# A change to a kernel

A Trainium2 kernel in Tile. Each change is traced through the code before it is run; then its result is given, and at the end why.

## The inputs

From the reference program:

~~~python
D_MODEL = 1024
BATCH = 1
SEQ = 1024
DEPTH = 1
CHUNK = 64
MIX_WIDTH = D_MODEL
ATT_WIDTH = MIX_WIDTH // 2
GMLP_WIDTH = MIX_WIDTH - ATT_WIDTH
ATT_HEAD_DIM = 64
ATT_VDIM = 2 * ATT_HEAD_DIM
ATT_HEADS = ATT_WIDTH // ATT_VDIM
Q_BLOCK = 128
GMLP_BLOCK = 128
GMLP_GROUPS = 4
GMLP_GROUP_DIM = GMLP_WIDTH // GMLP_GROUPS
IN_WIDTH = 3 * ATT_WIDTH + 2 * GMLP_WIDTH
PEER_HEADS = 8
PEER_KEYS = 128
PEER_EXPERTS = PEER_KEYS * PEER_KEYS
PEER_TOPK = 16
PEER_QDIM = 256
PEER_HALF = PEER_QDIM // 2
PEER_TOKEN_BLOCK = 128
EPS = 1e-6
kernel_name = 'hybrid_diffattn_gmlp_peer_block'
_drawn_inputs = setup_inputs
def setup_inputs(seed: int = 0) -> dict:
    key = jax.random.key(seed)
    ks = jax.random.split(key, 20)
    f32 = jnp.float32
    nrm = lambda k, shp, sc: jax.random.normal(k, shp, f32) * sc
    return {
        'x': nrm(ks[0], (BATCH, SEQ, D_MODEL), 1.0),
        'w_in': nrm(ks[1], (DEPTH, D_MODEL, IN_WIDTH), D_MODEL ** -0.5),
        'lam_q1': nrm(ks[2], (DEPTH, ATT_HEAD_DIM), 0.1),
        'lam_k1': nrm(ks[3], (DEPTH, ATT_HEAD_DIM), 0.1),
        'lam_q2': nrm(ks[4], (DEPTH, ATT_HEAD_DIM), 0.1),
        'lam_k2': nrm(ks[5], (DEPTH, ATT_HEAD_DIM), 0.1),
        'g_subln': 1.0 + nrm(ks[6], (DEPTH, ATT_VDIM), 0.02),
        'w_s': nrm(ks[7], (DEPTH, GMLP_GROUPS, GMLP_BLOCK, GMLP_BLOCK), GMLP_BLOCK ** -0.5),
        'b_s': 1.0 + nrm(ks[8], (DEPTH, GMLP_GROUPS, GMLP_BLOCK), 0.02),
        'g_gv': 1.0 + nrm(ks[9], (DEPTH, GMLP_WIDTH), 0.02),
        'g_gout': 1.0 + nrm(ks[10], (DEPTH, GMLP_WIDTH), 0.02),
        'w_out': nrm(ks[11], (DEPTH, MIX_WIDTH, D_MODEL), MIX_WIDTH ** -0.5),
        'g_mix': 1.0 + nrm(ks[12], (DEPTH, D_MODEL), 0.02),
        'g_ffn': 1.0 + nrm(ks[13], (DEPTH, D_MODEL), 0.02),
        'peer_wq': nrm(ks[14], (DEPTH, D_MODEL, PEER_HEADS * PEER_QDIM), D_MODEL ** -0.5),
        'peer_keys': nrm(ks[15], (DEPTH, PEER_HEADS, 2, PEER_KEYS, PEER_HALF), PEER_HALF ** -0.5),
        'peer_wu': nrm(ks[16], (DEPTH, PEER_EXPERTS, D_MODEL), D_MODEL ** -0.5),
        'peer_wv': nrm(ks[17], (DEPTH, PEER_EXPERTS, D_MODEL), PEER_HEADS ** -0.5),
        'g_final': 1.0 + nrm(ks[18], (D_MODEL,), 0.02),
    }
def setup_inputs(seed=0):
    import zlib
    import numpy as np
    out = dict(_drawn_inputs(seed))
    spreads = {}
    factors = {'g_subln': 10.582,
     'b_s': 26.703,
     'g_gv': 21.018,
     'g_gout': 8.636,
     'g_ffn': 8.732,
     'g_final': 8.42}
    for name, (base, spread) in spreads.items():
        noise = np.random.default_rng([zlib.crc32(name.encode()), seed]).standard_normal(out[name].shape)
        drawn = base * np.exp(spread * noise) if base else spread * noise
        out[name] = __import__('jax').numpy.asarray(drawn.astype(out[name].dtype))
    for name, factor in factors.items():
        out[name] = (out[name] * factor).astype(out[name].dtype)
    return out
~~~

## The kernel

This version passes the check below. Parts that the changes do not touch are left out, as marked.

~~~python
from contextlib import ExitStack
import concourse.bass as bass
import concourse.tile as tile
from concourse import mybir
from concourse.masks import make_identity
F32 = mybir.dt.float32
F32R = mybir.dt.float32r
BF16 = mybir.dt.bfloat16
I32 = mybir.dt.int32
U32 = mybir.dt.uint32
AF = mybir.ActivationFunctionType
ALU = mybir.AluOpType
AX = mybir.AxisListType
PSUM = bass.MemoryType.PSUM
DRAM = bass.MemoryType.DRAM
P = 128
D = 1024
NT = 1024
NB = NT // P
DC = D // P
HD = 64
NH = 4
PH = 8
K = 16
NPAIR = PH * K
EPS = 1e-6
SLOPES = [2.0 ** (-8.0 * (h + 1) / NH) for h in range(NH)]
LAM_INIT = 0.2
NEG = -1e30
PASSES = [[0, 1], [2, 3], [4, 5], [6, 7]]
PW = 2
GATHER = [0, 1, 6, 7]
DENSE = [2, 3, 4, 5]
ND = len(DENSE)
TD = ND * P
TB = 16
NTB = TD // TB
GRP = 4
FRONT_POOL = 1.0
DENSE_POOL = 0.33
WS = 3
# ... lines 42 to 44 left out
PLAN = "A0:34 A0:01g2 B0 Y0 D0 S0 X T0 u0 A1:34201 A2:20134 M1 B1 Y1 D1 S1 A3:01234 B2 M2 T1 Y2 M3 D2 B3 S2 T2 G1 Y3 Z G2 D3 S3 T3"
SEQ = "d u1 v0 v1 u6 v6 u7 v7"
GAT = 5
GAT2 = 3
X4 = 2
UG = {3: 3, 4: 2}
WP = 3
MIXED = "v1 u6 v6 u7 v7"
OH2 = "pq"
OH1 = "da"
TCK = dict(schedule_with_timeline_sim=True)
def peer_block(tc, d):
    nc = tc.nc
    dve, act, pe, pool, sp = nc.vector, nc.scalar, nc.tensor, nc.gpsimd, nc.sync
    with ExitStack() as ctx:
        E = ctx.enter_context
        cp = E(tc.tile_pool(name="consts", bufs=1))
        dram = E(tc.tile_pool(name="scratch", bufs=1, space=DRAM))
        smg = E(tc.tile_pool(name="smallg", bufs=2))
        gat = E(tc.tile_pool(name="gather", bufs=GAT))
        gxn = E(tc.tile_pool(name="gxn", bufs=1))
        sel = E(tc.tile_pool(name="sel", bufs=6))
        accp = E(tc.tile_pool(name="accp", bufs=4, space=PSUM))
        smp = E(tc.tile_pool(name="smp", bufs=3, space=PSUM))
        vpsp = E(tc.tile_pool(name="vpsp", bufs=1, space=PSUM))
        def col(pool_, name, n):
            t = pool_.tile([P, n], F32, name="c_" + name)
            sp.dma_start(t, d[name])
            return t
        def row(pool_, name, n):
            t = pool_.tile([P, n], F32, name="r_" + name)
            sp.dma_start(t, d[name].partition_broadcast(P))
            return t
        ident = cp.tile([P, P], F32, name="ident")
        make_identity(nc, ident)
        gffn = col(cp, "g_ffn", DC)
        lo_n = {}
        def lo_eng(kind, share):
            n = lo_n[kind] = lo_n.get(kind, 0) + 1
            return pool if int(n * share) != int((n - 1) * share) else dve
        def rsqrt(ms, n, inv, name, sm):
            v = sm.tile([P, 8], F32, name=name + "_v", tag="rs_v")[:, :n]
            y = sm.tile([P, 8], F32, name=name + "_y", tag="rs_y")[:, :n]
            t = sm.tile([P, 8], F32, name=name + "_t", tag="rs_t")[:, :n]
            dve.tensor_scalar(v, ms, inv, EPS, ALU.mult, ALU.add)
            dve.tensor_scalar(t.bitcast(I32), v.bitcast(I32), 1, None, ALU.logical_shift_right)
            dve.tensor_scalar(y.bitcast(I32), t.bitcast(I32), -1, 0x5F3759DF, ALU.mult, ALU.add)
            for _ in range(3):
                dve.scalar_tensor_tensor(t, y, -0.5, y, op0=ALU.mult, op1=ALU.mult)
                dve.tensor_tensor(t, t, v, ALU.mult)
                dve.scalar_tensor_tensor(y, t, 1.5, y, op0=ALU.add, op1=ALU.mult)
            return y
        def transpose_split(src, sc, hi, lo, i, pp, tag, name, qs=(0, 1)):
            ts_ = slice(i * P, (i + 1) * P)
            for n, q in enumerate(qs):
                pt = pp.tile([P, 512], F32, name=f"{name}p{q}", tag=tag)
                for j in range(4):
                    pe.transpose(pt[:, j * P:(j + 1) * P], src[:, (n * 4 + j) * P:(n * 4 + j + 1) * P], ident)
                for j in range(4):
                    c = q * 4 + j
                    pj = pt[:, j * P:(j + 1) * P]
                    act.activation(hi[:, c, ts_], pj, AF.Copy, scale=sc[:, c:c + 1])
                    if lo is None:
                        continue
                    dve.scalar_tensor_tensor(lo[:, c, ts_], pj, sc[:, c:c + 1], hi[:, c, ts_],
                                             op0=ALU.mult, op1=ALU.subtract)
        x1_d = [dram.tile([P, D], F32, name=f"x1_{b}") for b in range(NB)]
        gd = dram.tile([P, NTB, P, TB], F32, name="gd")
        sel_t = {}
        rs2_t = {}
        def front():
            fs = ExitStack()
            E2 = fs.enter_context
            kv = E2(tc.tile_pool(name="kv", bufs=1))
            sm = E2(tc.tile_pool(name="small", bufs=4))
            tpool = E2(tc.tile_pool(name="tp", bufs=2))
            wp = E2(tc.tile_pool(name="wp", bufs=WP))
            f1 = E2(tc.tile_pool(name="f1", bufs=1))
            f2 = E2(tc.tile_pool(name="f2", bufs=2))
            f4 = E2(tc.tile_pool(name="f4", bufs=X4))
            gmix = col(kv, "g_mix", DC)
            gsub = col(kv, "g_subln", 1)
            ggout = col(kv, "g_gout", 4)
            bsT = col(kv, "b_s", 4)
            ggv_r = row(kv, "g_gv", 512)
            wsT = kv.tile([P, 4, P], F32, name="wsT")
            sp.dma_start(wsT, d["w_s"])
            pool.affine_select(out=wsT, in_=wsT, compare_op=ALU.is_ge, fill=0.0, base=0,
                               pattern=[[0, 4], [1, P]], channel_multiplier=-1)
            wo_sc = kv.tile([P, DC], F32, name="wo_sc")
            dve.tensor_scalar(wo_sc[:, 0:4], gsub[:, 0:1].to_broadcast([P, 4]), 1.0 - LAM_INIT, None, ALU.mult)
            dve.tensor_copy(wo_sc[:, 4:8], ggout)
            base_i = gat.tile([P, NT], I32, name="base_i", tag="gat")
            base = kv.tile([P, NT], F32, name="base")
# ... lines 139 to 142 left out
            io_i = kv.tile([P, K], I32, name="io_i")
            iota16 = kv.tile([P, K], BF16, name="iota16")
            pool.iota(io_i, pattern=[[1, K]], base=0, channel_multiplier=0)
            dve.tensor_copy(iota16, io_i)
            lamv = gat.tile([P, 4 * HD], F32, name="lamv", tag="gat")
            sp.dma_start(lamv, d["lam"].partition_broadcast(P))
            lj = kv.tile([P, HD], F32, name="lj")
            ls = kv.tile([P, 2], F32, name="ls")
# ... lines 151 to 153 left out
            le = kv.tile([P, 2], F32, name="le")
            act.activation(le, ls, AF.Exp)
            neglam = kv.tile([P, 1], F32, name="neglam")
            dve.scalar_tensor_tensor(neglam, le[:, 1:2], -LAM_INIT, le[:, 0:1], op0=ALU.add, op1=ALU.subtract)
            att = ExitStack()
            a1 = att.enter_context(tc.tile_pool(name="a1", bufs=1))
            a2 = att.enter_context(tc.tile_pool(name="a2", bufs=2))
            a4 = att.enter_context(tc.tile_pool(name="a4", bufs=4))
            kT = a1.tile([P, NH, NT], F32, name="kT")
            vv = [a1.tile([P, 512], F32, name=f"v{b}") for b in range(NB)]
            wss = ExitStack()
            ws = wss.enter_context(tc.tile_pool(name="ws", bufs=WS))
            wsl = wss.enter_context(tc.tile_pool(name="wsl", bufs=1))
            S = {}
            def split_w(src, name):
                hi = ws.tile([P, 512], F32R, name=name + "h", tag="wh")
                lo = ws.tile([P, 512], F32R, name=name + "l", tag="wl")
                act.activation(hi, src, AF.Copy)
                lo_eng("w", FRONT_POOL).tensor_tensor(lo, src, hi, ALU.subtract)
                return hi, lo
            def pieces(src, name, whole):
                for q in range(DC // 2):
                    wr = wp.tile([P, 2, 512], F32, name=f"{name}_{q}", tag="wraw")
                    sp.dma_start(wr, src(q))
                    for j in range(2):
                        w = wr[:, j, :]
                        yield (q * 2 + j, (w, None) if whole else split_w(w, f"{name}_{q}_{j}"))
            def mm(ps, s_, m_, first, last, **kw):
                ops = [(0, 0)] if s_[1] is None else [(0, 0), (0, 1), (1, 0)]
                for n, (i, j) in enumerate(ops):
                    pe.matmul(ps, s_[i], m_[j], start=first and n == 0, stop=last and n == len(ops) - 1, **kw)
            def pair(name, stage):
                if stage[1] != "0":
                    return tpool.tile([P, DC, PW * P], F32, name=name, tag="t"), None
                return [q.tile([P, DC, PW * P], F32R, name=name + x, tag="t") for q, x in ((tpool, "h"), (wsl, "l"))]
            def cut(T, *ix):
                return [t if t is None else t[ix] for t in T]
            def at(i):
                return slice(i * P, (i + 1) * P)
            def project(T, src, name, blocks):
                ps = [accp.tile([P, 512], F32, name=f"{name}_{b}", tag="acc") for b in blocks]
                for dc, w in pieces(src, name, T[1] is None):
                    for i in range(len(blocks)):
                        mm(ps[i], cut(T, slice(None), dc, at(i)), w, dc == 0, dc == DC - 1)
                return ps
            def rms4(src, name, scale=None):
                m4 = sm.tile([P, 4], F32, name=name + "m", tag="m4")
                jk = f2.tile([P, D], BF16, name=name + "j", tag="jk", bufs=1)
                for g in range(4):
                    gs = slice(g * P, (g + 1) * P)
                    act.activation(jk[:, gs], src[:, gs], AF.Square, accum_out=m4[:, g:g + 1],
                                   scale=1.0 if scale is None else scale[:, g:g + 1])
                return rsqrt(m4, 4, 1.0 / P, name, sm)
            def gmlp(p, pp=smp, tag="smp"):
                for b in PASSES[p]:
                    gate(b, pp, tag)
            def gate(b, pp, tag):
                gv, y = S[4, b], S[3, b]
                r4 = rms4(gv, f"rg{b}")
                for g in range(4):
                    gs = slice(g * P, (g + 1) * P)
                    dve.scalar_tensor_tensor(gv[:, gs], gv[:, gs], r4[:, g:g + 1], ggv_r[:, gs], op0=ALU.mult, op1=ALU.mult)
                pg = pp.tile([P, 512], F32, name=f"pg{b}", tag=tag)
                for g in range(4):
                    gs = slice(g * P, (g + 1) * P)
                    pe.matmul(pg[:, gs], wsT[:, g, :], gv[:, gs], start=True, stop=True)
                for g in range(4):
                    gs = slice(g * P, (g + 1) * P)
                    dve.scalar_tensor_tensor(y[:, gs], pg[:, gs], bsT[:, g:g + 1], y[:, gs], op0=ALU.add, op1=ALU.mult)
                r4b = rms4(y, f"ry{b}")
                for g in range(4):
                    gs = slice(g * P, (g + 1) * P)
                    act.activation(y[:, gs], y[:, gs], AF.Copy, scale=r4b[:, g:g + 1])
            def norm_x(p):
                xT = pair(f"xT{p}", f"A{p}")
                for i, b in enumerate(PASSES[p]):
                    xt = f4.tile([P, D], F32, name=f"x_{b}", tag="x4k")
                    sp.dma_start(xt, d["x"][b * P:(b + 1) * P, :])
                    ms = sm.tile([P, 1], F32, name=f"ms_{b}", tag="ms")
                    jk = f2.tile([P, D], BF16, name=f"jk_{b}", tag="jk", bufs=1)
                    act.activation(jk, xt, AF.Square, accum_out=ms)
                    r = rsqrt(ms, 1, 1.0 / D, f"rx{b}", sm)
                    act.activation(xt, xt, AF.Copy, scale=r)
                    transpose_split(xt, gmix, xT[0], xT[1], i, accp, "acc", f"xT{b}")
                return xT
            def stage_a(p, order):
                blocks = PASSES[p]
                nt = len(blocks) * P
                t0 = blocks[0] * P
                if ("xT", p) not in S:
                    S["xT", p] = norm_x(p)
                xT = S["xT", p]
                def natural(c):
                    ps = project(xT, lambda q: d["w_in"][:, q * 2:q * 2 + 2, c * 512:(c + 1) * 512], f"wi{p}_{c}", blocks)
                    for i, b in enumerate(blocks):
                        if c == 2:
                            act.activation(vv[b], ps[i], AF.Copy)
                        else:
                            t = a2.tile([P, 512], F32, name=f"ug{c}_{b}", tag=f"ug{c}", bufs=UG[c])
                            act.activation(t, ps[i], AF.Gelu_apprx_tanh)
                            S[c, b] = t
                def transposed(c):
                    ps = [accp.tile([P, 512], F32, name=f"qk{p}_{c}_{i}", tag="acc") for i in range(2)]
                    src = lambda q: d["w_in"][:, q * 2:q * 2 + 2, c * 512:(c + 1) * 512]
                    for dc, w in pieces(src, f"wi{p}_{c}", xT[1] is None):
                        for h in range(NH):
                            o_ = ps[h // 2][:, (h % 2) * nt:(h % 2) * nt + nt]
                            mm(o_, cut(w, slice(None), slice(h * P, (h + 1) * P)), cut(xT, slice(None), dc, slice(0, nt)),
                               dc == 0 and h % 2 == 0, dc == DC - 1, skip_group_check=True)
                    if c == 0:
                        S["q", p] = a2.tile([P, NH, PW * P], F32, name=f"qT{p}", tag="qT")
                        for h in range(NH):
                            act.activation(S["q", p][:, h, :nt], ps[h // 2][:, (h % 2) * nt:(h % 2) * nt + nt], AF.Copy,
                                           scale=HD ** -0.5 / SLOPES[h])
                    else:
                        for h in range(0, NH, 2):
                            act.activation(kT[:, h:h + 2, t0:t0 + nt],
                                           ps[h // 2][:, :2 * nt].rearrange("p (a b) -> p a b", a=2), AF.Copy)
                for c in order:
                    if c == "g":
                        gmlp(p, accp, "acc")
                    elif c in "01":
                        transposed(int(c))
                    else:
                        natural(int(c))
            def stage_b(p):
# ... lines 280 to 284 left out
                def scores(b, h):
                    L = (b + 1) * P
                    bi = blocks.index(b)
                    z = sm.tile([P, 2], F32, name=f"z{b}_{h}", tag="z")
                    pm = []
                    for m in range(2):
                        t = a4.tile([P, NT], F32, name=f"t{b}_{h}_{m}", tag="t")
                        nm = sm.tile([P, 2], F32, name=f"nm{b}_{h}_{m}", tag="nm")
                        nq = (L + 511) // 512
                        for q in range(nq):
                            l0, l1 = q * 512, min(L, q * 512 + 512)
                            s_ps = smp.tile([P, 512], F32, name=f"s{b}_{h}_{m}_{q}", tag="smp")
# ... lines 297 to 306 left out
                def values(b, h):
                    L = (b + 1) * P
                    pm, z = pend.pop((b, h))
                    if h == 0:
                        mix[b] = a2.tile([P, 512], F32, name=f"mix{b}", tag="mo")
                        S["iz", b] = sm.tile([P, NH], F32, name=f"iz{b}", tag="iz")
                        S["o", b] = smp.tile([P, 512], F32, name=f"ops{b}", tag="smp")
                    iz, o_ps = S["iz", b], S["o", b]
                    cz = sm.tile([P, 1], F32, name=f"cz{b}_{h}", tag="cz")
# ... lines 316 to 319 left out
                    for k0 in range(0, b + 1, 4):
                        kn = min(4, b + 1 - k0)
                        pt = smp.tile([P, 512], F32, name=f"at{b}_{h}_{k0}", tag="smp")
                        for j in range(kn):
                            pe.transpose(pt[:, j * P:(j + 1) * P], pm[0][:, (k0 + j) * P:(k0 + j + 1) * P], ident)
                        aT = a2.tile([P, 512], F32, name=f"aT{b}_{h}_{k0}", tag="aT")
                        act.activation(aT[:, :kn * P], pt[:, :kn * P], AF.Copy)
                        for j in range(kn):
                            pe.matmul(o_ps[:, h * P:(h + 1) * P], aT[:, j * P:(j + 1) * P],
                                      vv[k0 + j][:, h * P:(h + 1) * P], start=(k0 + j == 0), stop=(k0 + j == b))
                    if h == NH - 1:
                        r4 = rms4(o_ps, f"ro{b}", iz)
                        f = sm.tile([P, NH], F32, name=f"fo{b}", tag="fo")
                        dve.tensor_tensor(f, r4, iz, ALU.mult)
                        for g in range(4):
                            gs = slice(g * P, (g + 1) * P)
                            act.activation(mix[b][:, gs], o_ps[:, gs], AF.Copy, scale=f[:, g:g + 1])
                        transpose_split(mix[b], wo_sc, mT[0], mT[1], blocks.index(b), smp, "smp", f"mT{b}a", (0,))
                scores(*jobs[0])
                for n, j in enumerate(jobs):
                    if n + 1 < len(jobs):
                        scores(*jobs[n + 1])
                    values(*j)
                S["mT", p] = mT
            def stage_y(p):
                mT = S["mT", p]
                for i, b in enumerate(PASSES[p]):
                    transpose_split(S[3, b], wo_sc, mT[0], mT[1], i, smp, "smp", f"mT{b}b", (1,))
            def stage_d(p):
                blocks = PASSES[p]
                x1 = {b: f4.tile([P, D], F32, name=f"x1_{b}", tag="x4k") for b in blocks}
                for b in blocks:
                    sp.dma_start(x1[b], d["x"][b * P:(b + 1) * P, :])
                for hf in range(2):
                    hs = slice(hf * 512, (hf + 1) * 512)
                    ps = project(S["mT", p], lambda q: d["w_out"][:, q * 2:q * 2 + 2, hs], f"wo{p}_{hf}", blocks)
                    for i, b in enumerate(blocks):
                        dve.tensor_tensor(x1[b][:, hs], x1[b][:, hs], ps[i], ALU.add)
                sT = pair(f"sT{p}", f"S{p}")
                for i, b in enumerate(blocks):
                    sp.dma_start(x1_d[b], x1[b])
                    ms = sm.tile([P, 1], F32, name=f"ms2_{b}", tag="ms")
                    jk = f2.tile([P, D], BF16, name=f"jk2_{b}", tag="jk", bufs=1)
                    act.activation(jk, x1[b], AF.Square, accum_out=ms)
                    rs2_t[b] = sel.tile([P, 1], F32, name=f"rs2_{b}", tag="rs2")
                    dve.tensor_copy(rs2_t[b], rsqrt(ms, 1, 1.0 / D, f"rf{b}", sm))
                    act.activation(x1[b], x1[b], AF.Copy, scale=rs2_t[b])
                    pp, tag = (accp, "acc") if p == len(PASSES) - 1 else (smp, "smp")
                    transpose_split(x1[b], gffn, sT[0], sT[1], i, pp, tag, f"sT{b}")
                S["sT", p] = sT
            def stage_s(p):
                blocks = PASSES[p]
                for b in blocks:
                    vi = f2.tile([P, 2, PH, 2, K], F32, name=f"vi{b}", tag="vi")
                    S["vi", b] = (vi[:, 0], vi[:, 1].bitcast(U32))
                T = S["sT", p]
                nt = len(blocks) * P
                def query(c):
                    kt = f2.tile([P, 4, P], F32, name=f"kt{p}_{c}", tag="kt")
                    sp.dma_start(kt, d["keys"][:, c * 4:(c + 1) * 4, :])
                    ps = [accp.tile([P, 512], F32, name=f"pq{p}_{c}_{i}", tag="acc") for i in range(2)]
# ... lines 381 to 385 left out
                    qT = f2.tile([P, 4, PW * P], F32, name=f"sq{p}_{c}", tag="sq")
# ... lines 387 to 389 left out
                def top(c, kt, qT):
                    for i, b in enumerate(blocks):
                        vals, idxs = S["vi", b]
                        ps = accp.tile([P, 512], F32, name=f"ss{b}_{c}", tag="acc")
                        for q in range(4):
                            pe.matmul(ps[:, q * P:(q + 1) * P], qT[:, q, at(i)], kt[:, q, :], start=True, stop=True)
                        for q in range(4):
# ... lines 397 to 399 left out
                            rep = sm.tile([P, P], F32, name=f"rep{b}_{c}_{q}", tag="rep", bufs=2)
# ... lines 401 to 412 left out
            def select(b):
# ... lines 414 to 416 left out
                cand = f1.tile([P, PH, 64], F32, name=f"cand{b}", tag="cand")
# ... lines 418 to 424 left out
                best = f1.tile([P, PH, K], F32, name=f"best{b}", tag="best")
                pos = f1.tile([P, PH, K], U32, name=f"pos{b}", tag="pos")
                for h in range(PH):
# ... lines 428 to 430 left out
                    rep = sm.tile([P, P], F32, name=f"rc{b}_{h}", tag="rep", bufs=2)[:, :64]
# ... lines 432 to 434 left out
                pf, ii, jj, t, m56 = [f1.tile([P, n], BF16, name=f"{x}{b}", tag=x) for x in ("pf", "ii", "jj", "tt", "m56")]
# ... lines 436 to 447 left out
                idb = f1.tile([P, PH, 2, K], BF16, name=f"idb{b}", tag="idb")
                dve.tensor_copy(idb, idxs)
                got = []
                for w, (nm, src) in enumerate((("i", ii), ("j", jj))):
                    oh = f1.tile([P, PH, K, K], BF16, name=f"oh{nm}{b}", tag="oh")
# ... lines 453 to 456 left out
                    if w == 0:
                        r = sel.tile([P, n], F32, name=f"ri{b}", tag="ri")
                    elif b in DENSE:
                        r = sel.tile([P, n], F32, name=f"rj{b}", tag="rj", bufs=ND)
                    else:
                        r = f1.tile([P, n], F32, name=f"rj{b}", tag="rjg")
# ... lines 463 to 466 left out
                g = sel.tile([P, n], F32, name=f"g{b}", tag="g")
# ... lines 468 to 470 left out
                zs = sm.tile([P, PH], F32, name=f"zs{b}", tag="zs")
# ... lines 472 to 477 left out
            def stage_t(p):
                for b in PASSES[p]:
                    select(b)
# ... lines 481 to 497 left out
        def gates(blocks, pp, tag, bufs):
            gs = ExitStack()
            g1 = gs.enter_context(tc.tile_pool(name="g1", bufs=1))
            io_i = g1.tile([P, P], I32, name="dio")
            iota = g1.tile([P, P], F32, name="iota")
            pool.iota(io_i, pattern=[[1, P]], base=0, channel_multiplier=0)
            dve.tensor_copy(iota, io_i)
            for b in blocks:
                bi = DENSE.index(b)
                gT = g1.tile([P, 4, P], F32, name=f"gT{b}", tag="gT", bufs=bufs["gt"])
                for k_, s_ in enumerate(sel_t[b]):
                    pt = pp.tile([P, 512], F32, name=f"gt{b}_{k_}", tag=tag)
# ... lines 510 to 512 left out
                for c in range(P // TB):
                    ci = bi * (P // TB) + c
                    st = g1.tile([P, P, TB], F32, name=f"st{ci}", tag="st", bufs=bufs["st"])
                    for t0 in range(0, TB, 4):
                        t_ = c * TB + t0
                        oh2 = g1.tile([P, 4, P], F32, name=f"oh2_{ci}_{t0}", tag="oh2", bufs=bufs["o2"])
                        oh1 = g1.tile([P, 4, P], F32, name=f"oh1_{ci}_{t0}", tag="oh1", bufs=bufs["o1"])
# ... lines 520 to 544 left out
                        pg = pp.tile([P, 512], F32, name=f"pgg{ci}_{t0}", tag=tag)
# ... lines 546 to 551 left out
        def fetch(b, src, ix, nm):
            k_ = ring[0] % (GAT + GAT2)
            ring[0] += 1
            if f"{src[2]}{b}" in MIXED and k_ >= GAT:
                t = gat2.tile([P, D], F32, name=f"{nm}", tag="gat2")
            else:
                t = gat.tile([P, D], F32, name=f"{nm}", tag="gat")
            pool.indirect_dma_start(out=t, out_offset=None, in_=d[src],
                                    in_offset=bass.IndirectOffsetOnAxis(ap=ix, axis=0))
            return t
        G = {}
        def gather_u(b):
            n = NPAIR
            ef, _, g = sel_t[b]
            idx = gxn.tile([P, n], I32, name=f"idx{b}", tag="idx", bufs=2)
            dve.tensor_copy(idx, ef)
            xn = gxn.tile([P, D], F32, name=f"xn{b}", tag="xn")
            x1 = gat.tile([P, D], F32, name=f"gx1{b}", tag="gat")
            pool.dma_start(x1, x1_d[b])
            gr = gat.tile([P, D], F32, name=f"gr{b}", tag="gat")
            pool.dma_start(gr, d["g_ffn_row"].partition_broadcast(P))
            dve.scalar_tensor_tensor(xn, x1, rs2_t[b], gr, op0=ALU.mult, op1=ALU.mult)
            h = gxn.tile([P, n], F32, name=f"h{b}", tag="h")
# ... lines 575 to 577 left out
            a = gxn.tile([P, n], F32, name=f"a{b}", tag="a")
# ... lines 579 to 581 left out
        def gather_v(b):
            n = NPAIR
            a, idx = G[b]
            y = gxn.tile([P, D], F32, name=f"y{b}", tag="xn")
# ... lines 586 to 589 left out
            ms = smg.tile([P, 2], F32, name=f"msg_{b}", tag="msg")
            jk = gxn.tile([P, D], BF16, name=f"jk3_{b}", tag="jk", bufs=1)
            act.activation(jk, y, AF.Square, accum_out=ms[:, 0:1])
            r = rsqrt(ms[:, 0:1], 1, 1.0 / D, f"rl{b}", smg)
            gf = gat.tile([P, D], F32, name=f"gf{b}", tag="gat")
            pool.dma_start(gf, d["g_final"].partition_broadcast(P))
            dve.scalar_tensor_tensor(y, y, r, gf, op0=ALU.mult, op1=ALU.mult)
            sp.dma_start(d["out"][b * P:(b + 1) * P, :], y)
        def dense():
            fs = ExitStack()
            E2 = fs.enter_context
            d1 = E2(tc.tile_pool(name="d1", bufs=1))
            d2 = E2(tc.tile_pool(name="d2", bufs=2))
            dA = E2(tc.tile_pool(name="dA", bufs=GRP))
            smd = E2(tc.tile_pool(name="smalld", bufs=2))
            xh = d1.tile([P, DC, TD], F32R, name="xh")
            xl = d1.tile([P, DC, TD], F32R, name="xl")
            acc = {}
            for i, b in enumerate(DENSE):
                acc[b] = d1.tile([P, D], F32, name=f"dacc{b}")
                sp.dma_start(acc[b], x1_d[b])
                xs = d2.tile([P, D], F32, name=f"dxs{b}", tag="ur")
                act.activation(xs, acc[b], AF.Copy, scale=rs2_t[b])
                transpose_split(xs, gffn, xh, xl, i, accp, "acc", f"dT{b}")
            def vbuf(x, dt, name):
                return d1.tile([P, GRP, D], dt, name=name, tag="v" + x)
            for gi in range(P // GRP):
                if gi % 2 == 0:
                    gg = [d2.tile([P, NTB // 2, 2 * GRP, TB], F32, name=f"gg{gi}_{i}", tag="gg", bufs=3) for i in range(2)]
                    for i in range(2):
                        sp.dma_start(gg[i], gd[:, i * NTB // 2:(i + 1) * NTB // 2, gi * GRP:(gi + 2) * GRP, :])
                vh, vl = vbuf("h", F32R, f"vh{gi}"), vbuf("l", F32R, f"vl{gi}")
                ah, al = [], []
                for k_ in range(GRP):
                    e = gi * GRP + k_
                    ur = d2.tile([P, D], F32, name=f"ur{e}", tag="ur")
                    sp.dma_start(ur, d["w_uT"][e])
                    uh = d2.tile([P, D], F32R, name=f"uh{e}", tag="uh")
                    ul = d2.tile([P, D], F32R, name=f"ul{e}", tag="ul")
                    act.activation(uh, ur, AF.Copy)
                    lo_eng("d", DENSE_POOL).tensor_tensor(ul, ur, uh, ALU.subtract)
                    hp = accp.tile([P, 512], F32, name=f"hp{e}", tag="acc")
                    for dc in range(DC):
                        ds_ = slice(dc * P, (dc + 1) * P)
                        pe.matmul(hp[:, :TD], uh[:, ds_], xh[:, dc, :], start=(dc == 0), stop=False)
                        pe.matmul(hp[:, :TD], uh[:, ds_], xl[:, dc, :], start=False, stop=False)
                        pe.matmul(hp[:, :TD], ul[:, ds_], xh[:, dc, :], start=False, stop=(dc == DC - 1))
                    ga = d2.tile([P, NTB, TB], F32, name=f"ga{e}", tag="ga")
                    gf = ga.rearrange("p a b -> p (a b)")
                    act.activation(gf, hp[:, :TD], AF.Gelu_apprx_tanh)
                    for i in range(2):
                        gh = ga[:, i * NTB // 2:(i + 1) * NTB // 2, :]
                        dve.tensor_tensor(gh, gh, gg[i][:, :, gi % 2 * GRP + k_, :], ALU.mult)
                    a_h = dA.tile([P, TD], F32R, name=f"ah{e}", tag="ah")
                    a_l = dA.tile([P, TD], F32R, name=f"al{e}", tag="al")
                    act.activation(a_h, gf, AF.Copy)
                    dve.tensor_tensor(a_l, gf, a_h, ALU.subtract)
                    ah.append(a_h)
                    al.append(a_l)
                    vr = d2.tile([P, D], F32, name=f"vr{e}", tag="vr")
                    sp.dma_start(vr, d["w_v"][e * P:(e + 1) * P, :])
                    act.activation(vh[:, k_, :], vr, AF.Copy)
                    lo_eng("d", DENSE_POOL).tensor_tensor(vl[:, k_, :], vr, vh[:, k_, :], ALU.subtract)
                for bi, b in enumerate(DENSE):
                    bs = slice(bi * P, (bi + 1) * P)
                    for hf in range(2):
                        hs = slice(hf * 512, (hf + 1) * 512)
                        op = accp.tile([P, 512], F32, name=f"op{gi}_{b}_{hf}", tag="acc")
                        for k_ in range(GRP):
                            pe.matmul(op, ah[k_][:, bs], vh[:, k_, hs], start=(k_ == 0), stop=False)
                            pe.matmul(op, ah[k_][:, bs], vl[:, k_, hs], start=False, stop=False)
                            pe.matmul(op, al[k_][:, bs], vh[:, k_, hs], start=False, stop=(k_ == GRP - 1))
                        dve.tensor_tensor(acc[b][:, hs], acc[b][:, hs], op, ALU.add)
            gfin = d2.tile([P, D], F32, name="gfin", tag="ur")
            sp.dma_start(gfin, d["g_final"].partition_broadcast(P))
            for b in DENSE:
                ms = smd.tile([P, 1], F32, name=f"ms3_{b}", tag="ms")
                jk = d2.tile([P, D], BF16, name=f"jk3_{b}", tag="ga")
                act.activation(jk, acc[b], AF.Square, accum_out=ms)
                r = rsqrt(ms, 1, 1.0 / D, f"rl{b}", smd)
                dve.scalar_tensor_tensor(acc[b], acc[b], r, gfin, op0=ALU.mult, op1=ALU.mult)
                sp.dma_start(d["out"][b * P:(b + 1) * P, :], acc[b])
            fs.close()
        front()
        gat2 = E(tc.tile_pool(name="gather2", bufs=GAT2))
        for w in SEQ.split():
            if w == "d":
                dense()
            else:
                (gather_u if w[0] == "u" else gather_v)(int(w[1:]))
def _layouts(inputs):
    import numpy as np
    c = np.ascontiguousarray
    def chunked(a):
        return c(a.reshape(-1, P, a.shape[-1]).transpose(1, 0, 2))
# ... lines 685 to 705 left out
def kernel(**inputs):
# ... lines 707 to 713 left out
    for name, a in _layouts(inputs).items():
        arrays[f"in_{name}_dram"] = a
        d[name] = nc.dram_tensor(f"in_{name}_dram", a.shape, _mybir.dt.from_np(a.dtype), kind="ExternalInput").ap()
    d["out"] = nc.dram_tensor("out_0_dram", (NT, D), _mybir.dt.from_np(_np.dtype("float32")), kind="ExternalOutput").ap()
# ... lines 718 to 722 left out
~~~

## The check

Each version is built for the chip and then run in the instruction-level simulator with its race detector on. The run must end, and the outputs must be finite and agree with the reference within bounds. A version can fail by a data race, a semaphore race, a deadlock, NaN or inf, wrong values, a read of memory that it has not written, or a refusal by the build. The simulator fills memory that was never written with NaN and refuses most reads of bytes that still belong to an earlier tile. Tile gives a tile its slot at its first write; tiles of one tag take their slots in the order in which the code first writes them, while other ready work may be reordered; a deadlock over slots is found when the kernel is built.

## Change 1, to the kernel above

~~~diff
--- before.py
+++ after.py
@@ -36,8 +36,8 @@
 TB = 16
 NTB = TD // TB
 GRP = 4
+KEPT = 6
 FRONT_POOL = 1.0
-DENSE_POOL = 0.33
 WS = 3
 G1B = (2, 3)
 G1 = dict(st=1, o1=2, o2=3, gt=1)
@@ -50,7 +50,7 @@
 UG = {3: 3, 4: 2}
 WP = 3
 MIXED = "v1 u6 v6 u7 v7"
-OH2 = "pq"
+OH2 = "d"
 OH1 = "da"
 TCK = dict(schedule_with_timeline_sim=True)
 def peer_block(tc, d):
@@ -64,9 +64,6 @@
         gat = E(tc.tile_pool(name="gather", bufs=GAT))
         gxn = E(tc.tile_pool(name="gxn", bufs=1))
         sel = E(tc.tile_pool(name="sel", bufs=6))
-        accp = E(tc.tile_pool(name="accp", bufs=4, space=PSUM))
-        smp = E(tc.tile_pool(name="smp", bufs=3, space=PSUM))
-        vpsp = E(tc.tile_pool(name="vpsp", bufs=1, space=PSUM))
         def col(pool_, name, n):
             t = pool_.tile([P, n], F32, name="c_" + name)
             sp.dma_start(t, d[name])
@@ -115,6 +112,9 @@
         def front():
             fs = ExitStack()
             E2 = fs.enter_context
+            accp = E2(tc.tile_pool(name="accp", bufs=4, space=PSUM))
+            smp = E2(tc.tile_pool(name="smp", bufs=3, space=PSUM))
+            vpsp = E2(tc.tile_pool(name="vpsp", bufs=1, space=PSUM))
             kv = E2(tc.tile_pool(name="kv", bufs=1))
             sm = E2(tc.tile_pool(name="small", bufs=4))
             tpool = E2(tc.tile_pool(name="tp", bufs=2))
@@ -196,45 +196,50 @@
                     for i in range(len(blocks)):
                         mm(ps[i], cut(T, slice(None), dc, at(i)), w, dc == 0, dc == DC - 1)
                 return ps
-            def rms4(src, name, scale=None):
-                m4 = sm.tile([P, 4], F32, name=name + "m", tag="m4")
+            def rms4(srcs, name, scale=None):
+                n = 4 * len(srcs)
+                m4 = sm.tile([P, 8], F32, name=name + "m", tag="m4")[:, :n]
                 jk = f2.tile([P, D], BF16, name=name + "j", tag="jk", bufs=1)
-                for g in range(4):
-                    gs = slice(g * P, (g + 1) * P)
-                    act.activation(jk[:, gs], src[:, gs], AF.Square, accum_out=m4[:, g:g + 1],
+                for g in range(n):
+                    gs = slice(g % 4 * P, (g % 4 + 1) * P)
+                    act.activation(jk[:, gs], srcs[g // 4][:, gs], AF.Square, accum_out=m4[:, g:g + 1],
                                    scale=1.0 if scale is None else scale[:, g:g + 1])
-                return rsqrt(m4, 4, 1.0 / P, name, sm)
+                return rsqrt(m4, n, 1.0 / P, name, sm)
             def gmlp(p, pp=smp, tag="smp"):
-                for b in PASSES[p]:
-                    gate(b, pp, tag)
-            def gate(b, pp, tag):
-                gv, y = S[4, b], S[3, b]
-                r4 = rms4(gv, f"rg{b}")
-                for g in range(4):
-                    gs = slice(g * P, (g + 1) * P)
-                    dve.scalar_tensor_tensor(gv[:, gs], gv[:, gs], r4[:, g:g + 1], ggv_r[:, gs], op0=ALU.mult, op1=ALU.mult)
-                pg = pp.tile([P, 512], F32, name=f"pg{b}", tag=tag)
-                for g in range(4):
-                    gs = slice(g * P, (g + 1) * P)
-                    pe.matmul(pg[:, gs], wsT[:, g, :], gv[:, gs], start=True, stop=True)
-                for g in range(4):
-                    gs = slice(g * P, (g + 1) * P)
-                    dve.scalar_tensor_tensor(y[:, gs], pg[:, gs], bsT[:, g:g + 1], y[:, gs], op0=ALU.add, op1=ALU.mult)
-                r4b = rms4(y, f"ry{b}")
-                for g in range(4):
-                    gs = slice(g * P, (g + 1) * P)
-                    act.activation(y[:, gs], y[:, gs], AF.Copy, scale=r4b[:, g:g + 1])
+                bl = PASSES[p]
+                r4 = rms4([S[4, b] for b in bl], f"rg{p}")
+                for i, b in enumerate(bl):
+                    gv, y = S[4, b], S[3, b]
+                    for g in range(4):
+                        gs = slice(g * P, (g + 1) * P)
+                        dve.scalar_tensor_tensor(gv[:, gs], gv[:, gs], r4[:, i * 4 + g:i * 4 + g + 1], ggv_r[:, gs],
+                                                 op0=ALU.mult, op1=ALU.mult)
+                    pg = pp.tile([P, 512], F32, name=f"pg{b}", tag=tag)
+                    for g in range(4):
+                        gs = slice(g * P, (g + 1) * P)
+                        pe.matmul(pg[:, gs], wsT[:, g, :], gv[:, gs], start=True, stop=True)
+                    for g in range(4):
+                        gs = slice(g * P, (g + 1) * P)
+                        dve.scalar_tensor_tensor(y[:, gs], pg[:, gs], bsT[:, g:g + 1], y[:, gs], op0=ALU.add, op1=ALU.mult)
+                r4b = rms4([S[3, b] for b in bl], f"ry{p}")
+                for i, b in enumerate(bl):
+                    y = S[3, b]
+                    for g in range(4):
+                        gs = slice(g * P, (g + 1) * P)
+                        act.activation(y[:, gs], y[:, gs], AF.Copy, scale=r4b[:, i * 4 + g:i * 4 + g + 1])
             def norm_x(p):
                 xT = pair(f"xT{p}", f"A{p}")
+                xt = {}
+                ms = sm.tile([P, PW], F32, name=f"ms_{p}", tag="ms")
                 for i, b in enumerate(PASSES[p]):
-                    xt = f4.tile([P, D], F32, name=f"x_{b}", tag="x4k")
-                    sp.dma_start(xt, d["x"][b * P:(b + 1) * P, :])
-                    ms = sm.tile([P, 1], F32, name=f"ms_{b}", tag="ms")
+                    xt[b] = f4.tile([P, D], F32, name=f"x_{b}", tag="x4k")
+                    sp.dma_start(xt[b], d["x"][b * P:(b + 1) * P, :])
                     jk = f2.tile([P, D], BF16, name=f"jk_{b}", tag="jk", bufs=1)
-                    act.activation(jk, xt, AF.Square, accum_out=ms)
-                    r = rsqrt(ms, 1, 1.0 / D, f"rx{b}", sm)
-                    act.activation(xt, xt, AF.Copy, scale=r)
-                    transpose_split(xt, gmix, xT[0], xT[1], i, accp, "acc", f"xT{b}")
+                    act.activation(jk, xt[b], AF.Square, accum_out=ms[:, i:i + 1])
+                r = rsqrt(ms, PW, 1.0 / D, f"rx{p}", sm)
+                for i, b in enumerate(PASSES[p]):
+                    act.activation(xt[b], xt[b], AF.Copy, scale=r[:, i:i + 1])
+                    transpose_split(xt[b], gmix, xT[0], xT[1], i, accp, "acc", f"xT{b}")
                 return xT
             def stage_a(p, order):
                 blocks = PASSES[p]
@@ -328,7 +333,7 @@
                             pe.matmul(o_ps[:, h * P:(h + 1) * P], aT[:, j * P:(j + 1) * P],
                                       vv[k0 + j][:, h * P:(h + 1) * P], start=(k0 + j == 0), stop=(k0 + j == b))
                     if h == NH - 1:
-                        r4 = rms4(o_ps, f"ro{b}", iz)
+                        r4 = rms4([o_ps], f"ro{b}", iz)
                         f = sm.tile([P, NH], F32, name=f"fo{b}", tag="fo")
                         dve.tensor_tensor(f, r4, iz, ALU.mult)
                         for g in range(4):
@@ -356,13 +361,15 @@
                     for i, b in enumerate(blocks):
                         dve.tensor_tensor(x1[b][:, hs], x1[b][:, hs], ps[i], ALU.add)
                 sT = pair(f"sT{p}", f"S{p}")
+                ms = sm.tile([P, PW], F32, name=f"ms2_{p}", tag="ms")
                 for i, b in enumerate(blocks):
                     sp.dma_start(x1_d[b], x1[b])
-                    ms = sm.tile([P, 1], F32, name=f"ms2_{b}", tag="ms")
                     jk = f2.tile([P, D], BF16, name=f"jk2_{b}", tag="jk", bufs=1)
-                    act.activation(jk, x1[b], AF.Square, accum_out=ms)
-                    rs2_t[b] = sel.tile([P, 1], F32, name=f"rs2_{b}", tag="rs2")
-                    dve.tensor_copy(rs2_t[b], rsqrt(ms, 1, 1.0 / D, f"rf{b}", sm))
+                    act.activation(jk, x1[b], AF.Square, accum_out=ms[:, i:i + 1])
+                rs2 = sel.tile([P, PW], F32, name=f"rs2_{p}", tag="rs2")
+                dve.tensor_copy(rs2, rsqrt(ms, PW, 1.0 / D, f"rf{p}", sm))
+                for i, b in enumerate(blocks):
+                    rs2_t[b] = rs2[:, i:i + 1]
                     act.activation(x1[b], x1[b], AF.Copy, scale=rs2_t[b])
                     pp, tag = (accp, "acc") if p == len(PASSES) - 1 else (smp, "smp")
                     transpose_split(x1[b], gffn, sT[0], sT[1], i, pp, tag, f"sT{b}")
@@ -598,28 +605,40 @@
         def dense():
             fs = ExitStack()
             E2 = fs.enter_context
-            d1 = E2(tc.tile_pool(name="d1", bufs=1))
-            d2 = E2(tc.tile_pool(name="d2", bufs=2))
-            dA = E2(tc.tile_pool(name="dA", bufs=GRP))
+            hop = E2(tc.tile_pool(name="hop", bufs=2, space=PSUM, reuse_waits="tile"))
+            yps = E2(tc.tile_pool(name="yps", bufs=1, space=PSUM, reuse_waits="tile"))
+            d1 = E2(tc.tile_pool(name="d1", bufs=1, reuse_waits="tile"))
+            d2 = E2(tc.tile_pool(name="d2", bufs=2, reuse_waits="tile"))
+            dA = E2(tc.tile_pool(name="dA", bufs=GRP, reuse_waits="tile"))
             smd = E2(tc.tile_pool(name="smalld", bufs=2))
             xh = d1.tile([P, DC, TD], F32R, name="xh")
             xl = d1.tile([P, DC, TD], F32R, name="xl")
+            for i, b in enumerate(DENSE):
+                xs = d2.tile([P, D], F32, name=f"dxs{b}", tag="ur")
+                sp.dma_start(xs, x1_d[b])
+                act.activation(xs, xs, AF.Copy, scale=rs2_t[b])
+                transpose_split(xs, gffn, xh, xl, i, hop, "ho", f"dT{b}")
+            outs = [(bi, hf) for bi in range(ND) for hf in range(2)]
+            stay, turn = outs[:KEPT], outs[KEPT:]
             acc = {}
-            for i, b in enumerate(DENSE):
+            for b in sorted({DENSE[o[0]] for o in turn}):
                 acc[b] = d1.tile([P, D], F32, name=f"dacc{b}")
                 sp.dma_start(acc[b], x1_d[b])
-                xs = d2.tile([P, D], F32, name=f"dxs{b}", tag="ur")
-                act.activation(xs, acc[b], AF.Copy, scale=rs2_t[b])
-                transpose_split(xs, gffn, xh, xl, i, accp, "acc", f"dT{b}")
-            def vbuf(x, dt, name):
-                return d1.tile([P, GRP, D], dt, name=name, tag="v" + x)
-            for gi in range(P // GRP):
+            kept = {o: yps.tile([P, 512], F32, name=f"y{o[0]}_{o[1]}") for o in stay}
+            NG = P // GRP
+            def product(ps, o, e, av, first, last):
+                ah, al, vh, vl = av
+                bs, hs = slice(o[0] * P, (o[0] + 1) * P), slice(o[1] * 512, (o[1] + 1) * 512)
+                pe.matmul(ps, ah[:, bs], vh[:, hs], start=first, stop=False, skip_group_check=True)
+                pe.matmul(ps, ah[:, bs], vl[:, hs], start=False, stop=False, skip_group_check=True)
+                pe.matmul(ps, al[:, bs], vh[:, hs], start=False, stop=last, skip_group_check=True)
+            for gi in range(NG):
                 if gi % 2 == 0:
-                    gg = [d2.tile([P, NTB // 2, 2 * GRP, TB], F32, name=f"gg{gi}_{i}", tag="gg", bufs=3) for i in range(2)]
-                    for i in range(2):
-                        sp.dma_start(gg[i], gd[:, i * NTB // 2:(i + 1) * NTB // 2, gi * GRP:(gi + 2) * GRP, :])
-                vh, vl = vbuf("h", F32R, f"vh{gi}"), vbuf("l", F32R, f"vl{gi}")
-                ah, al = [], []
+                    gg = d2.tile([P, NTB, 2 * GRP, TB], F32, name=f"gg{gi}", tag="gg")
+                    sp.dma_start(gg, gd[:, :, gi * GRP:(gi + 2) * GRP, :])
+                vh = d1.tile([P, GRP, D], F32R, name=f"vh{gi}", tag="vh")
+                vl = d1.tile([P, GRP, D], F32R, name=f"vl{gi}", tag="vl")
+                av = []
                 for k_ in range(GRP):
                     e = gi * GRP + k_
                     ur = d2.tile([P, D], F32, name=f"ur{e}", tag="ur")
@@ -627,8 +646,8 @@
                     uh = d2.tile([P, D], F32R, name=f"uh{e}", tag="uh")
                     ul = d2.tile([P, D], F32R, name=f"ul{e}", tag="ul")
                     act.activation(uh, ur, AF.Copy)
-                    lo_eng("d", DENSE_POOL).tensor_tensor(ul, ur, uh, ALU.subtract)
-                    hp = accp.tile([P, 512], F32, name=f"hp{e}", tag="acc")
+                    dve.tensor_tensor(ul, ur, uh, ALU.subtract)
+                    hp = hop.tile([P, 512], F32, name=f"hp{e}", tag="ho")
                     for dc in range(DC):
                         ds_ = slice(dc * P, (dc + 1) * P)
                         pe.matmul(hp[:, :TD], uh[:, ds_], xh[:, dc, :], start=(dc == 0), stop=False)
@@ -637,37 +656,41 @@
                     ga = d2.tile([P, NTB, TB], F32, name=f"ga{e}", tag="ga")
                     gf = ga.rearrange("p a b -> p (a b)")
                     act.activation(gf, hp[:, :TD], AF.Gelu_apprx_tanh)
-                    for i in range(2):
-                        gh = ga[:, i * NTB // 2:(i + 1) * NTB // 2, :]
-                        dve.tensor_tensor(gh, gh, gg[i][:, :, gi % 2 * GRP + k_, :], ALU.mult)
+                    dve.tensor_tensor(ga, ga, gg[:, :, gi % 2 * GRP + k_, :], ALU.mult)
                     a_h = dA.tile([P, TD], F32R, name=f"ah{e}", tag="ah")
                     a_l = dA.tile([P, TD], F32R, name=f"al{e}", tag="al")
                     act.activation(a_h, gf, AF.Copy)
                     dve.tensor_tensor(a_l, gf, a_h, ALU.subtract)
-                    ah.append(a_h)
-                    al.append(a_l)
                     vr = d2.tile([P, D], F32, name=f"vr{e}", tag="vr")
                     sp.dma_start(vr, d["w_v"][e * P:(e + 1) * P, :])
                     act.activation(vh[:, k_, :], vr, AF.Copy)
-                    lo_eng("d", DENSE_POOL).tensor_tensor(vl[:, k_, :], vr, vh[:, k_, :], ALU.subtract)
-                for bi, b in enumerate(DENSE):
-                    bs = slice(bi * P, (bi + 1) * P)
-                    for hf in range(2):
-                        hs = slice(hf * 512, (hf + 1) * 512)
-                        op = accp.tile([P, 512], F32, name=f"op{gi}_{b}_{hf}", tag="acc")
-                        for k_ in range(GRP):
-                            pe.matmul(op, ah[k_][:, bs], vh[:, k_, hs], start=(k_ == 0), stop=False)
-                            pe.matmul(op, ah[k_][:, bs], vl[:, k_, hs], start=False, stop=False)
-                            pe.matmul(op, al[k_][:, bs], vh[:, k_, hs], start=False, stop=(k_ == GRP - 1))
-                        dve.tensor_tensor(acc[b][:, hs], acc[b][:, hs], op, ALU.add)
+                    dve.tensor_tensor(vl[:, k_, :], vr, vh[:, k_, :], ALU.subtract)
+                    av.append((a_h, a_l, vh[:, k_, :], vl[:, k_, :]))
+                for k_ in range(GRP):
+                    for o in stay:
+                        product(kept[o], o, gi * GRP + k_, av[k_], gi + k_ == 0, gi == NG - 1 and k_ == GRP - 1)
+                for o in turn:
+                    op = hop.tile([P, 512], F32, name=f"op{gi}_{o[0]}_{o[1]}", tag="ho")
+                    for k_ in range(GRP):
+                        product(op, o, gi * GRP + k_, av[k_], k_ == 0, k_ == GRP - 1)
+                    y = acc[DENSE[o[0]]][:, o[1] * 512:(o[1] + 1) * 512]
+                    dve.tensor_tensor(y, y, op, ALU.add)
             gfin = d2.tile([P, D], F32, name="gfin", tag="ur")
             sp.dma_start(gfin, d["g_final"].partition_broadcast(P))
-            for b in DENSE:
-                ms = smd.tile([P, 1], F32, name=f"ms3_{b}", tag="ms")
+            ms = smd.tile([P, ND], F32, name="ms3", tag="ms")
+            for bi, b in enumerate(DENSE):
+                if b not in acc:
+                    acc[b] = d1.tile([P, D], F32, name=f"dx{b}", tag="vh" if bi % 2 else "vl")
+                    sp.dma_start(acc[b], x1_d[b])
+                for hf in range(2):
+                    if (bi, hf) in kept:
+                        y = acc[b][:, hf * 512:(hf + 1) * 512]
+                        dve.tensor_tensor(y, y, kept[bi, hf], ALU.add)
                 jk = d2.tile([P, D], BF16, name=f"jk3_{b}", tag="ga")
-                act.activation(jk, acc[b], AF.Square, accum_out=ms)
-                r = rsqrt(ms, 1, 1.0 / D, f"rl{b}", smd)
-                dve.scalar_tensor_tensor(acc[b], acc[b], r, gfin, op0=ALU.mult, op1=ALU.mult)
+                act.activation(jk, acc[b], AF.Square, accum_out=ms[:, bi:bi + 1])
+            r = rsqrt(ms, ND, 1.0 / D, "rl", smd)
+            for bi, b in enumerate(DENSE):
+                dve.scalar_tensor_tensor(acc[b], acc[b], r[:, bi:bi + 1], gfin, op0=ALU.mult, op1=ALU.mult)
                 sp.dma_start(d["out"][b * P:(b + 1) * P, :], acc[b])
             fs.close()
         front()
~~~

### Trace

**Step 1. The hunks in order.**
- Constants: `KEPT = 6` added, `DENSE_POOL` removed, and `OH2` becomes `"d"` (its reader lies in left-out lines of `gates`).
- PSUM pools `accp` (4), `smp` (3) and `vpsp` (1) move from `peer_block` into `front`.
- `rms4` takes a list, `m4` is [P, 8], and `gmlp` handles both blocks of a pass with one `r4` and one `r4b`.
- `norm_x` uses one `ms` [P, 2] and one rsqrt for two `x4k` tiles.
- `values` calls `rms4([o_ps], ...)`.
- `stage_d` makes one `rs2` [P, 2] per pass, and `rs2_t[b]` becomes a slice of it.
- `dense`, head: new PSUM pools `hop` (2) and `yps` (1 per tag), `reuse_waits="tile"`, and `xs` loaded straight from `x1_d`.
- `dense`, loop: six outputs stay in `kept` banks, two go through `op`; `gg` becomes one tile.
- `dense`, tail: one `ms` [P, 4], one rsqrt for all four blocks, and `acc[b]` for absent blocks taken under tags `vh`/`vl`.

**Step 2. Names.** Does a removed name survive? `DENSE_POOL` was read only in `dense`, where both uses become `dve.tensor_tensor`. `lo_eng("w", FRONT_POOL)` still finds its name. `accp` in `dense` is replaced by `hop`. `gmlp(p, pp=smp, ...)` is defined inside `front` after `smp`. `gates` takes `pp` as an argument. Whether left-out lines of `gather_u` or `gather_v` use `vpsp` cannot be seen, and the closing of `fs` in `front` is left out too; neither is guessed at.

**Step 3. `rms4` and `gmlp`.** For a pass, n = 8; g = 0..3 reads `srcs[0]`, g = 4..7 reads `srcs[1]`, each with columns `g % 4 * P`. `m4[:, :8]` is fully written before `rsqrt(m4, 8, ...)`, whose tiles are [P, 8]. The readers use `i * 4 + g`, at most 7. With `iz` the list has one entry, so `scale[:, g:g + 1]` stays within 4 columns.

Can holding two blocks at once starve `ug4` (2 slots) or `ug3` (3 slots)? M1 needs blocks 2 and 3. S[3,3] takes the slot of S[3,0], freed by Y0, which the plan puts before A1. A2's `ug4` tiles wait for M1, while M1 uses `smp` and needs nothing from A2's later tiles. S[3,5] waits for Y1 on block 2, which needs M1 and B1 only. S[3,7] waits for Y2, which needs M2 on blocks 4 and 5. No circle arises in the printed lines.

**Step 4. `norm_x` and `stage_d`.** Two `x4k` tiles are live until the shared `r` exists, and `X4 = 2` gives two slots, so both squares can run. `ms[:, 0]` and `ms[:, 1]` are both written before `rsqrt(ms, PW, ...)`. In `stage_d` two `x1` tiles were already live together. `rs2` has four tiles in six slots, so no slot is reused, and each reader of `rs2_t[b]` gets a column written by `tensor_copy`.

**Step 5. PSUM in `dense`.** `yps` has six distinct names; names without a tag act as separate tags here, as `vv` in a `bufs=1` pool keeps eight live tiles. Six banks plus two of `hop` make eight, given that the front's pools have closed.

Does an interleaved start destroy a sum? Each `kept` tile is [P, 512] fp32, a whole 2 KiB bank. The Trainium skill's PSUM page says that a first matmul clears the written-bits of its own bank only. `first` is `gi + k_ == 0`, true only for gi = 0, k_ = 0, and only the first of the three matmuls carries it. gi = 15, k_ = 2 accumulates, and gi = 31, k_ = 3 sets `stop`. The sums hold 128 experts each. `turn` is (3,0) and (3,1), with `op` added into `acc[5]`, loaded from `x1_d[5]`.

**Step 6. `gg`.** NTB = 32, so the tile is [P, 32, 8, 16] fp32 = 16 KiB, two slots, 32 KiB against 24 KiB before; three `dacc` tiles of 4 KiB go away. gi = 0 loads experts 0..7, gi = 1 reads index 4..7 of it, and gi = 30 loads 120..127. The multiply has [P, 32, 16] on each side. This place is sound.

**Step 7. The tail of `dense`.** Before it, `acc` holds only b = 5, since `turn` names only bi = 3. The loop over `DENSE = [2, 3, 4, 5]` runs:
- bi = 0, b = 2: not in `acc`; tag is `"vh" if bi % 2 else "vl"`, so `vl`.
- bi = 1, b = 3: tag `vh`.
- bi = 2, b = 4: tag `vl` again.
- bi = 3, b = 5: already in `acc`.

`d1` is opened with `bufs=1`, so tag `vl` has one slot. It goes from `vl31` to `dx2` once the last products have read it, which is fine: `kept` for b = 2 finishes and the add and the square run. Then `sp.dma_start(acc[b], x1_d[b])` for b = 4 is the first write of `dx4` and needs that slot.

When does `dx2` let it go? Its later accessors are `dve.scalar_tensor_tensor(acc[b], acc[b], r[:, bi:bi + 1], gfin, ...)` and the store to `d["out"]`, both in the second loop. Those need `r = rsqrt(ms, ND, 1.0 / D, "rl", smd)`, which reads all four columns of `ms`.

Column 2 of `ms` is written by `act.activation(jk, acc[b], AF.Square, accum_out=ms[:, bi:bi + 1])` with b = 4, which reads `dx4`.

**Step 8. Can anything break the circle?** `dx4` waits for the release of `dx2`; that waits for `r`; `r` waits for `ms[:, 2]`; that waits for `dx4`. Reordering does not help, since every link is a data dependence or the single slot. `vh` holds only `dx3` and is another tag. Could `reuse_waits="tile"` give a second slot? Its meaning is not stated by the Trainium skill, but the slot count is `bufs=1`, and `dx2` still has readers to come, so no legitimate wait can end. The old tail did rsqrt per block and kept four `dacc` tiles, so no such link existed.

**Step 9. Remaining operands.** `dve.tensor_tensor(y, y, kept[bi, hf], ALU.add)` has one PSUM input, which is legal on VectorE. `jk` under tag `ga` has two slots, each freed by its own square. `gfin` under `ur` stays alive without competing tiles afterwards.

**Step 10. Weighing.** The front's regrouping, the banks and the `gg` indices close. The tail holds a cycle over the single `vl` slot that is certain on every schedule: three blocks rest on two single-slot tags, and the shared rsqrt needs all of them alive together. The unseen uses of `vpsp` are only a possibility. The forecast is a deadlock over slots, found when the kernel is built.

Verdict before the run: it deadlocks (chance of passing: 4 in 100).

### Result

The version deadlocked.

~~~text
DeadlockException: Deadlock detected!
Tile dx4_18492 (needed by I-18493, InstDMACopy from kernel.py::684) is waiting for a slot of tag 'vl' of pool 'd1' (bufs=1); all of that tag's slots are held by dx2_18480.
If the tiles on a line above must be live at the same time, raise bufs= for their tag or give some of them another tag.
  line 741, in kernel: with _tile.TileContext(nc, **TCK) as tc:
~~~

## Trying a fix

Steps 7 and 8 found this fault: `dx4` waits at its load for the only `vl` slot of `d1`, which `dx2` holds until the shared `rsqrt`. Three tiles need slots together; tags `uh` and `ul` of `d2` offer two each, idle after the last products.

~~~diff
--- before.py
+++ after.py
@@ -681,5 +681,5 @@
             for bi, b in enumerate(DENSE):
                 if b not in acc:
-                    acc[b] = d1.tile([P, D], F32, name=f"dx{b}", tag="vh" if bi % 2 else "vl")
+                    acc[b] = d2.tile([P, D], F32, name=f"dx{b}", tag="uh" if bi % 2 else "ul")
                     sp.dma_start(acc[b], x1_d[b])
                 for hf in range(2):
~~~

`dx2` and `dx4` take the two `ul` slots and `dx3` one `uh` slot, so all four columns of `ms` can be written before any block is released. Each tile is [P, D] in four-byte elements, the size those tags already have, so no space is added. The old `uh` and `ul` tiles end with the `hp` products, which precede the tail. What remains is a fault elsewhere that the deadlock hid, such as a race or a value outside the bounds. Chance of passing: 88 in 100.

The patched version passed the check.

The check confirms that `dx4` gets a slot while `dx2` lives; the patched version was not run on a chip. The patch cures the fault for the check and gives up nothing of the change: the one `rsqrt` over `ND` columns stays. "Holds until the shared `rsqrt`" stops short: `dx2` keeps its slot until its own scaling and store after that. No hunk was tested alone.

## Why change 1 failed

The rule: a slot passes on only after its tile's last use, and, as the refusal's advice has it, tiles that must live at the same time need as many slots or other tags. Before the change each block had its own `dacc` tile, loaded at the head of `dense`, and its own `rsqrt`, so no block's slot depended on another's statistic.

On a chip. The build stops while the instructions are being ordered, so no program exists and nothing reaches a chip.

The trace in hindsight. Steps 7 and 8 decided it: two blocks on one `vl` slot, with the shared rsqrt closing the circle.

Step 5's "The sums hold 128 experts each" is false: `e` takes 128 values, and each product contracts over the 128 partitions, which hold the experts of `d["w_v"][e * P:(e + 1) * P, :]`, so a sum holds 128 × 128 = 16384 experts. Step 6's "experts 0..7" likewise are values of `e`, each a block of 128 experts. Neither slip bears on the deadlock.

Step 5 rested on a reading of untagged names and on the front's pools having closed; the left-out uses of `vpsp` in step 2 stayed open. The patched version keeps all those lines, so its pass settles these doubts for the build and the simulator. No second fault showed.

To carry over. When a per-block statistic is batched into one shared computation, count the tiles that must now stay live together until it finishes and its result is used, and compare that with the slots of each tag they use.
